# A change to a kernel

A Trainium2 kernel in Tile. Each change is traced through the code before it is run; then its result is given, and at the end why.

## The inputs

From the reference program:

~~~python
D_MODEL = 1024
BATCH = 1
SEQ = 256
DEPTH = 1
N_HEADS = 16
HEAD_DIM = D_MODEL // N_HEADS
ATTN_WIDTH = N_HEADS * HEAD_DIM
CONV_CHANNELS = D_MODEL
CONV_WIDTH = 31
MOBA_BLOCK = 256
MOBA_TOPK = 3
Q_CHUNK = 32
D_FF = 2816
EPS = 1e-6
NEG_INF = -1e30
IN_COLS = 2 * CONV_CHANNELS + 3 * ATTN_WIDTH + 2 * D_MODEL
SPLITS = (
    CONV_CHANNELS,
    2 * CONV_CHANNELS,
    2 * CONV_CHANNELS + ATTN_WIDTH,
    2 * CONV_CHANNELS + 2 * ATTN_WIDTH,
    2 * CONV_CHANNELS + 3 * ATTN_WIDTH,
    2 * CONV_CHANNELS + 3 * ATTN_WIDTH + D_MODEL,
)
kernel_name = 'hybrid_conformer_conv_moba_block'
_drawn_inputs = setup_inputs
def setup_inputs(seed: int = 0) -> dict:
    key = jax.random.key(seed)
    ks = jax.random.split(key, 20)
    L = DEPTH
    f32 = jnp.float32
    def normal(k, shape, fan_in):
        return jax.random.normal(k, shape, f32) * (fan_in ** -0.5)
    def gain(k, n):
        return 1.0 + 0.02 * jax.random.normal(k, (L, n), f32)
    def bias(k, n):
        return 0.02 * jax.random.normal(k, (L, n), f32)
    return {
        'x': jax.random.normal(ks[0], (BATCH, SEQ, D_MODEL), f32),
        'ffn1_norm': gain(ks[1], D_MODEL),
        'ffn1_w_gate': normal(ks[2], (L, D_MODEL, D_FF), D_MODEL),
        'ffn1_w_up': normal(ks[3], (L, D_MODEL, D_FF), D_MODEL),
        'ffn1_w_down': normal(ks[4], (L, D_FF, D_MODEL), D_FF),
        'mix_norm': gain(ks[5], D_MODEL),
        'w_in': normal(ks[6], (L, D_MODEL, IN_COLS), D_MODEL),
        'conv_dw': normal(ks[7], (L, CONV_WIDTH, CONV_CHANNELS), CONV_WIDTH),
        'conv_dw_bias': bias(ks[8], CONV_CHANNELS),
        'conv_ln_gain': gain(ks[9], CONV_CHANNELS),
        'conv_ln_bias': bias(ks[10], CONV_CHANNELS),
        'w_conv_proj': normal(ks[11], (L, CONV_CHANNELS, D_MODEL), CONV_CHANNELS),
        'q_norm': gain(ks[12], HEAD_DIM),
        'k_norm': gain(ks[13], HEAD_DIM),
        'w_attn_proj': normal(ks[14], (L, ATTN_WIDTH, D_MODEL), ATTN_WIDTH),
        'w_out': normal(ks[15], (L, D_MODEL, D_MODEL), D_MODEL),
        'ffn2_norm': gain(ks[16], D_MODEL),
        'ffn2_w_gate': normal(ks[17], (L, D_MODEL, D_FF), D_MODEL),
        'ffn2_w_up': normal(ks[18], (L, D_MODEL, D_FF), D_MODEL),
        'ffn2_w_down': normal(ks[19], (L, D_FF, D_MODEL), D_FF),
    }
def setup_inputs(seed=0):
    import zlib
    import numpy as np
    out = dict(_drawn_inputs(seed))
    spreads = {}
    factors = {'ffn1_norm': 6.046,
     'mix_norm': 6.681,
     'conv_dw_bias': 34.64,
     'conv_ln_gain': 170.547,
     'conv_ln_bias': 174.702,
     'q_norm': 24.936,
     'k_norm': 22.616,
     'ffn2_norm': 28.535}
    for name, (base, spread) in spreads.items():
        noise = np.random.default_rng([zlib.crc32(name.encode()), seed]).standard_normal(out[name].shape)
        drawn = base * np.exp(spread * noise) if base else spread * noise
        out[name] = jnp.asarray(drawn.astype(out[name].dtype))
    for name, factor in factors.items():
        out[name] = (out[name] * factor).astype(out[name].dtype)
    return out
~~~

## The kernel

This version passes the check below.

~~~python
from contextlib import nullcontext
import numpy as np
import concourse.bacc as bacc
import concourse.bass as bass
import concourse.tile as tile
from concourse import mybir
from concourse.bass_utils import run_bass_kernel_spmd
from concourse.masks import make_causal_mask, make_identity
F32 = mybir.dt.float32
F32R = mybir.dt.float32r
AF = mybir.ActivationFunctionType
ALU = mybir.AluOpType
AX = mybir.AxisListType
P = 128
S = 256
D = 1024
KD = D // P
FF = 2816
KF = FF // P
H = 16
HD = 64
TAPS = 31
EPS = 1e-6
NEG = -1e30
CH = 512
C_GM, C_G2, C_QN, C_KN = 0, 8, 16, 17
C_CB, C_LG, C_LB, C_DW = 18, 26, 34, 42
C_ALL = C_DW + KD * TAPS
KP = 2
RAW_BUFS, HI_BUFS, LO_BUFS = 5, 5, 5
B8_BUFS = 12
SIDE = 1.0, 1.6
PUMP = 3, 3, 3, 4
POOL_LO = 1.0
WARM = 8
LATER = 2
class Build:
    def __init__(self, nc, tc, io, pools):
        self.nc, self.tc, self.io = nc, tc, io
        self.const, self.wp, self.b8p, self.tmp, self.ps = pools
        self.bg = []
        self.share = 0.0
        self.credit = 0.0
        self.side = 0.0
        self.anchor = None
        self.later = []
    def big(self, name, dt=F32):
        return self.b8p.tile([P, 2048], dt, tag="b8", name=name)
    def acc(self):
        return self.ps.tile([P, CH], F32, tag="acc", name="acc", bufs=3)
    def cv(self):
        return self.ps.tile([P, CH], F32, tag="cv", name="cv", bufs=1)
    def tr(self):
        return self.ps.tile([P, CH], F32, tag="tr", name="tr", bufs=2)
    def tr2(self):
        return self.ps.tile([P, 2 * CH], F32, tag="tr2", name="tr2", bufs=1)
    def pump(self, n=1):
        self.credit += n
        with nullcontext():
            while self.credit >= 1 and self.bg:
                try:
                    next(self.bg[0])
                    self.credit -= 1
                except StopIteration:
                    self.bg.pop(0)
        if not self.bg:
            self.credit = 0
    def drain(self):
        while self.bg:
            self.pump(1000)
    def flush(self):
        todo, self.later = self.later, []
        for f in todo:
            f()
    def split(self, raw, hi, lo, pool_lo):
        nc = self.nc
        nc.scalar.copy(hi, raw)
        eng = nc.gpsimd if pool_lo else nc.vector
        ins = eng.tensor_tensor(lo, raw, hi.bitcast(F32), ALU.subtract)
        if not pool_lo:
            self.anchor = ins
    def gemm_first(self, x0, w0, rest, hT):
        nc = self.nc
        acc = [self.cv(), self.tr()]
        hTh, hTl = hT
        ah, al = self.parts(*hT)
        for k in range(KD):
            raw = self.wp.tile([P, KP * CH], F32, tag="raw", name="raw", bufs=RAW_BUFS)
            hi = self.wp.tile([P, KP * CH], F32R, tag="hi", name="hi", bufs=HI_BUFS)
            lo = self.wp.tile([P, KP * CH], F32R, tag="lo", name="lo", bufs=LO_BUFS)
            if k == 0:
                nc.sync.dma_start(x0, self.io["x0"])
                nc.sync.dma_start(raw[:, :CH], w0)
                xk = x0[:, KD:]
            else:
                self.last_dma = nc.sync.dma_start(raw[:, : CH + S], rest[:, k - 1, :])
                xk = raw[:, CH : CH + S]
            g = x0[:, k : k + 1]
            sl = slice(k * S, (k + 1) * S)
            nc.scalar.activation(hTh[:, sl], xk, AF.Copy, scale=g)
            nc.vector.scalar_tensor_tensor(
                hTl[:, sl], xk, g, hTh[:, sl].bitcast(F32), ALU.mult, ALU.subtract
            )
            self.split(raw[:, :CH], hi[:, :CH], lo[:, :CH], False)
            for t in range(2):
                o, st, sp = acc[t], k == 0, k == KD - 1
                nc.tensor.matmul(o, ah(k, t), hi[:, :CH], start=st, stop=False)
                nc.tensor.matmul(o, ah(k, t), lo[:, :CH], start=False, stop=False)
                nc.tensor.matmul(o, al(k, t), hi[:, :CH], start=False, stop=sp)
        return acc
    def gemm(self, w, c, n, kt, ah, al, pump=0, pool=0.0, split_k=None, side=None):
        nc = self.nc
        acc = [self.acc(), self.acc()]
        k0 = 0
        npiece = 0
        sizes = list(split_k) if split_k else []
        while sum(sizes) < kt:
            sizes.append(min(KP, kt - sum(sizes)))
        for kp in sizes:
            raw = self.wp.tile([P, KP * CH], F32, tag="raw", name="raw", bufs=RAW_BUFS)
            hi = self.wp.tile([P, KP * CH], F32R, tag="hi", name="hi", bufs=HI_BUFS)
            lo = self.wp.tile([P, KP * CH], F32R, tag="lo", name="lo", bufs=LO_BUFS)
            self.last_dma = nc.sync.dma_start(
                raw[:, : kp * n].rearrange("p (k n) -> p k n", n=n), w(c, k0, kp)
            )
            self.share += pool
            pool_lo = self.share >= 1.0
            if pool_lo:
                self.share -= 1.0
            self.split(raw[:, : kp * n], hi[:, : kp * n], lo[:, : kp * n], pool_lo)
            for t in range(2):
                o = acc[t][:, :n]
                for j in range(kp):
                    k = k0 + j
                    wh, wl = hi[:, j * n : (j + 1) * n], lo[:, j * n : (j + 1) * n]
                    st, sp = k == 0, k == kt - 1
                    nc.tensor.matmul(o, ah(k, t), wh, start=st, stop=False)
                    nc.tensor.matmul(o, ah(k, t), wl, start=False, stop=False)
                    nc.tensor.matmul(o, al(k, t), wh, start=False, stop=sp)
            k0 += kp
            npiece += 1
            if npiece == LATER:
                self.flush()
            if side is not None:
                self.side += side[1]
                while self.side >= 1:
                    self.side -= 1
                    next(side[0], None)
            self.pump(pump)
        return acc
    def rsqrt_mean(self, ss, n, width):
        nc = self.nc
        ms = self.tmp.tile([P, width], F32, tag=f"ms{width}", name="ms", bufs=2)
        nc.scalar.activation(ms, ss, AF.Copy, bias=EPS, scale=1.0 / n)
        r = self.tmp.tile([P, width], F32, tag=f"rs{width}", name="rs", bufs=4)
        nc.gpsimd.tensor_tensor(r, ms, self.neghalf[:, :width], ALU.pow)
        return r
    def sum_squares(self, x, ss, t, c):
        junk = self.tmp.tile([P, CH], F32, tag="junk", name="junk", bufs=2)
        self.nc.scalar.activation(
            junk, x[:, t * D + c * CH : t * D + (c + 1) * CH], AF.Square,
            accum_out=ss[:, c * 2 + t : c * 2 + t + 1],
        )
    def rms(self, ss):
        s2 = self.tmp.tile([P, 2], F32, tag="ss2", name="ss2", bufs=2)
        self.nc.vector.tensor_tensor(s2, ss[:, 0:2], ss[:, 2:4], ALU.add)
        return self.rsqrt_mean(s2, D, 2)
    def to_T(self, src, hi, lo, k0, n, gain=None):
        nc = self.nc
        ps = self.tr2() if n > 2 else self.tr()
        for j in range(n):
            for t in range(2):
                nc.tensor.transpose(
                    ps[:, j * S + t * P : j * S + (t + 1) * P], src(t, j), self.ident
                )
        return self.split_T(ps, hi, lo, k0, n, gain)
    def split_T(self, ps, hi, lo, k0, nk, gain):
        nc = self.nc
        if gain is None:
            h = hi[:, k0 * S : (k0 + nk) * S]
            ins = nc.scalar.copy(h, ps[:, : nk * S])
            nc.vector.tensor_tensor(
                lo[:, k0 * S : (k0 + nk) * S], ps[:, : nk * S], h.bitcast(F32), ALU.subtract
            )
            return ins
        for j in range(nk):
            g = self.cst[:, gain + k0 + j : gain + k0 + j + 1]
            h = hi[:, (k0 + j) * S : (k0 + j + 1) * S]
            p = ps[:, j * S : (j + 1) * S]
            nc.scalar.activation(h, p, AF.Copy, scale=g)
            nc.vector.scalar_tensor_tensor(
                lo[:, (k0 + j) * S : (k0 + j + 1) * S], p, g, h.bitcast(F32),
                ALU.mult, ALU.subtract,
            )
    @staticmethod
    def parts(hi, lo):
        def ap(x):
            if isinstance(x, list):
                return lambda k, t: x[k // 8][:, (k % 8) * S + t * P : (k % 8) * S + (t + 1) * P]
            return lambda k, t: x[:, k * S + t * P : k * S + (t + 1) * P]
        return ap(hi), ap(lo)
    def ffn(self, wgu, wd, hT, rstd_of, x, emit, tail=None, first=None):
        nc = self.nc
        ah, al = self.parts(*hT)
        aTh = [self.big(f"aTh{i}", F32R) for i in range(3)]
        aTl = [self.big(f"aTl{i}", F32R) for i in range(3)]
        c = 0
        widths = [CH] * (FF // CH) + ([FF % CH] if FF % CH else [])
        off = 0
        rstd = None
        for i, n in enumerate(widths):
            last = i == len(widths) - 1
            if not last:
                if first is not None and i == 0:
                    g = first()
                else:
                    g = self.gemm(wgu, c, n, KD, ah, al)
                c += 1
                u = None
                if rstd is None:
                    if first is not None:
                        u = self.gemm(wgu, c, n, KD, ah, al)
                    rstd = rstd_of()
                sg = []
                for t in range(2):
                    s = self.tmp.tile([P, CH], F32, tag="sg", name="sg", bufs=3)
                    nc.scalar.activation(
                        s[:, :n], g[t][:, :n], AF.Silu, scale=rstd[:, t : t + 1]
                    )
                    sg.append(s)
                if u is None:
                    u = self.gemm(wgu, c, n, KD, ah, al)
                c += 1
                up = [u[t][:, :n] for t in range(2)]
            else:
                g = self.gemm(wgu, c, 2 * n, KD, ah, al)
                c += 1
                sg = []
                for t in range(2):
                    s = self.tmp.tile([P, CH], F32, tag="sg", name="sg", bufs=3)
                    nc.scalar.activation(
                        s[:, :n], g[t][:, :n], AF.Silu, scale=rstd[:, t : t + 1]
                    )
                    sg.append(s)
                up = [g[t][:, n : 2 * n] for t in range(2)]
            av = []
            for t in range(2):
                a = self.tmp.tile([P, CH], F32, tag="av", name="av", bufs=3)
                nc.vector.scalar_tensor_tensor(
                    a[:, :n], up[t], rstd[:, t : t + 1], sg[t][:, :n], ALU.mult, ALU.mult
                )
                av.append(a)
            def transp(av=av, off=off, n=n):
                k = off // P
                self.to_T(
                    lambda t, q: av[t][:, q * P : (q + 1) * P],
                    aTh[k // 8], aTl[k // 8], k % 8, n // P,
                )
            self.later.append(transp)
            off += n
        dh, dl = self.parts(aTh, aTl)
        for c in range(D // CH):
            acc = self.gemm(wd, c, CH, KF, dh, dl)
            for t in range(2):
                emit(t, c, acc[t])
            if tail:
                tail(c)
    def residual_T(self, x_new, ss, hi, lo, gain):
        def transp(c):
            self.to_T(
                lambda t, q: x_new[:, t * D + c * CH + q * P : t * D + c * CH + (q + 1) * P],
                hi, lo, c * 4, 4, gain,
            )
            for t in range(2):
                self.sum_squares(x_new, ss, t, c)
        def tail(c):
            self.later.append(lambda: transp(c))
        return tail
    def conv(self, uT, i):
        nc = self.nc
        cst = self.cst
        acc = self.cv()
        for j in range(TAPS - 1, -1, -1):
            sh = TAPS - 1 - j
            for q in range(2):
                c = 2 * i + q
                w = cst[:, C_DW + c * TAPS + j : C_DW + c * TAPS + j + 1]
                o = acc[:, q * S + sh : (q + 1) * S]
                u = uT[i][:, q * S : (q + 1) * S - sh]
                if sh == 0:
                    nc.vector.tensor_scalar(
                        o, u, w, cst[:, C_CB + c : C_CB + c + 1], ALU.mult, ALU.add
                    )
                else:
                    nc.vector.scalar_tensor_tensor(o, u, w, o, ALU.mult, ALU.add)
            yield 1
        nc.scalar.copy(uT[i], acc)
    def conv_norm(self, yT, ynat):
        nc = self.nc
        for t in range(2):
            for c0 in range(0, KD, 4):
                ps = self.tr()
                for q in range(4):
                    c = c0 + q
                    nc.tensor.transpose(
                        ps[:, q * P : (q + 1) * P],
                        yT[c // 2][:, (c % 2) * S + t * P : (c % 2) * S + (t + 1) * P],
                        self.ident,
                    )
                nc.scalar.copy(ynat[:, t * D + c0 * P : t * D + (c0 + 4) * P], ps)
                yield 1
            st = self.tmp.tile([P, 2, 6], F32, tag="bst", name="bst", bufs=2)
            for c in range(2):
                nc.vector.bn_stats(st[:, c, :], ynat[:, t * D + c * CH : t * D + (c + 1) * CH])
            mv = self.tmp.tile([P, 2], F32, tag="mv", name="mv", bufs=2)
            nc.vector.bn_aggr(mv, st)
            r = self.rsqrt_mean(mv[:, 1:2], 1, 1)
            yield 1
            for c in range(2):
                y = ynat[:, t * D + c * CH : t * D + (c + 1) * CH]
                nc.vector.tensor_scalar(y, y, mv[:, 0:1], r, ALU.subtract, ALU.mult)
            yield 1
    def conv_act(self, ynat, hi, lo, after):
        nc = self.nc
        cst = self.cst
        for c in range(0, KD, 2):
            ps = self.tr()
            for q in range(2):
                for t in range(2):
                    nc.tensor.transpose(
                        ps[:, q * S + t * P : q * S + (t + 1) * P],
                        ynat[:, t * D + (c + q) * P : t * D + (c + q + 1) * P], self.ident,
                    )
            z = self.tmp.tile([P, CH], F32, tag="junk", name="z", bufs=2)
            with self.tc.issue_after(after.ins):
                for q in range(2):
                    nc.scalar.activation(
                        z[:, q * S : (q + 1) * S], ps[:, q * S : (q + 1) * S], AF.Silu,
                        bias=cst[:, C_LB + c + q : C_LB + c + q + 1],
                        scale=cst[:, C_LG + c + q : C_LG + c + q + 1],
                    )
            h = hi[:, c * S : (c + 2) * S]
            nc.scalar.copy(h, z)
            nc.vector.tensor_tensor(lo[:, c * S : (c + 2) * S], z, h.bitcast(F32), ALU.subtract)
    def head_norm(self, acc, rstd, c, dst, gain, rq=None):
        nc = self.nc
        xs = []
        for t in range(2):
            r1 = rstd[:, t : t + 1]
            x = self.tmp.tile([P, CH], F32, tag="sg", name="hx", bufs=3)
            nc.scalar.activation(x, acc[t], AF.Copy, scale=r1)
            sq = self.tmp.tile([P, CH], F32, tag="junk", name="hsq", bufs=2)
            nc.scalar.activation(sq, acc[t], AF.Square, scale=r1)
            ss = self.tmp.tile([P, 8], F32, tag="hss", name="hss", bufs=2)
            nc.vector.tensor_reduce(
                ss, sq.rearrange("p (h d) -> p h d", d=HD), AX.X, ALU.add
            )
            if rq is not None:
                ms = self.tmp.tile([P, 8], F32, tag="ms8", name="ms", bufs=2)
                nc.scalar.activation(ms, ss, AF.Copy, bias=HD * EPS)
                nc.gpsimd.tensor_tensor(rq[:, :, t], ms, self.neghalf, ALU.pow)
                xs.append(x)
                continue
            r = self.rsqrt_mean(ss, HD, 8)
            xn = self.tmp.tile([P, CH], F32, tag="av", name="hxn", bufs=3)
            nc.vector.tensor_tensor(
                xn.rearrange("p (h d) -> p h d", d=HD),
                x.rearrange("p (h d) -> p h d", d=HD),
                r.unsqueeze(2).to_broadcast((P, 8, HD)), ALU.mult,
            )
            xs.append(xn)
        def transp():
            ps = self.tr2()
            for q in range(4):
                for t in range(2):
                    nc.tensor.transpose(
                        ps[:, q * S + t * P : q * S + (t + 1) * P],
                        xs[t][:, q * P : (q + 1) * P], self.ident,
                    )
            k = c * 4
            nc.scalar.activation(
                dst[:, k * S : (k + 4) * S], ps, AF.Copy, scale=self.cst[:, gain : gain + 1]
            )
        self.later.append(transp)
    def attention(self, qT, kT, v, oh, ol, rq):
        nc = self.nc
        state = {}
        def blk(q, t):
            o = q * 3 * P + t * P
            return slice(o, o + (t + 1) * P)
        def score(b):
            both = self.tr2()
            ps = [both[:, :CH], both[:, CH:]]
            for t in range(2):
                for q in range(2):
                    r = slice(q * HD, (q + 1) * HD)
                    nc.tensor.matmul(
                        ps[q][:, t * P : t * P + (t + 1) * P],
                        qT[r, b * S + t * P : b * S + (t + 1) * P],
                        kT[r, b * S : b * S + (t + 1) * P],
                        start=True, stop=True,
                    )
            pr = self.tmp.tile([P, 6 * P], F32, tag="pr", name="pr", bufs=2)
            mx = both[:, 3 * P : 3 * P + 4]
            nb = self.tmp.tile([P, 4], F32, tag="nb", name="nb", bufs=2)
            sums = self.tmp.tile([P, 4], F32, tag="sums", name="sums", bufs=2)
            for q in range(2):
                for t in range(2):
                    i = q * 2 + t
                    nc.vector.tensor_tensor_reduce(
                        pr[:, blk(q, t)], ps[q][:, t * P : t * P + (t + 1) * P],
                        self.mask[:, (1 - t) * P :], 1.0, NEG,
                        ALU.add, ALU.max, mx[:, i : i + 1],
                    )
            f = rq[b // 4].rearrange("p h t -> p (h t)")[:, (b % 4) * 4 : (b % 4) * 4 + 4]
            self.anchor = nc.vector.scalar_tensor_tensor(
                nb, mx, -1.0, f, ALU.mult, ALU.mult
            )
            for q in range(2):
                for t in range(2):
                    i = q * 2 + t
                    nc.scalar.activation(
                        pr[:, blk(q, t)], pr[:, blk(q, t)], AF.Exp, bias=nb[:, i : i + 1],
                        scale=f[:, i : i + 1], accum_out=sums[:, i : i + 1],
                    )
            rs = self.tmp.tile([P, 4], F32, tag="rsum", name="rsum", bufs=2)
            nc.vector.reciprocal(rs, sums)
            for q in range(2):
                for t in range(2):
                    i = q * 2 + t
                    nc.scalar.activation(
                        pr[:, blk(q, t)], pr[:, blk(q, t)], AF.Copy, scale=rs[:, i : i + 1]
                    )
            state[b] = pr
        def flip(b):
            pr = state[b]
            pT = self.tmp.tile([P, 6 * P], F32, tag="pT", name="pT", bufs=2)
            ps = self.tr2()
            for q in range(2):
                for i in range(3):
                    o = (q * 3 + i) * P
                    nc.tensor.transpose(
                        ps[:, q * CH + i * P : q * CH + (i + 1) * P], pr[:, o : o + P], self.ident
                    )
            nc.scalar.copy(
                pT.rearrange("p (q n) -> p q n", q=2),
                ps.rearrange("p (q n) -> p q n", q=2)[:, :, : 3 * P],
            )
            state[b] = pT
        def value(b):
            pT = state.pop(b)
            ps = self.tr()
            for kt in range(2):
                for q in range(2):
                    h = b * 2 + q
                    o = q * 3 * P + kt * 2 * P
                    n = (2 - kt) * P
                    nc.tensor.matmul(
                        ps[q * HD : (q + 1) * HD, kt * P : S],
                        v[:, kt * D + h * HD : kt * D + (h + 1) * HD],
                        pT[:, o : o + n],
                        start=kt == 0, stop=kt == 1, skip_group_check=True,
                    )
            self.last_att = self.split_T(ps, oh, ol, b, 1, None)
        NB = H // 2
        for b in range(NB + 1):
            if b < NB:
                score(b)
                yield 1
            if b > 0:
                flip(b - 1)
                yield 1
                value(b - 1)
                yield 1
    def run(self):
        nc, tc, io = self.nc, self.tc, self.io
        cst = self.cst = self.const.tile([P, C_ALL], F32, name="cst")
        x = self.big("x")
        hTh, hTl = self.big("hTh", F32R), self.big("hTl", F32R)
        def w_of(name, kt, first=0):
            t = io[name]
            def f(c, k0, kp):
                base = (c - first) * P * kt * CH
                a = t[base : base + P * kt * CH].rearrange("(p k n) -> p k n", p=P, n=CH)
                return a[:, k0 : k0 + kp, :]
            return f
        warm = self.const.tile([P, 1], F32, name="warm")
        nc.vector.memset(warm, 0.0)
        nc.scalar.activation(warm, warm, AF.Silu)
        idle = self.const.tile([P, P], F32, name="idle")
        nc.vector.memset(idle, 0.0)
        wps = self.tr()
        for _ in range(WARM):
            nc.tensor.matmul(wps[:, :P], idle, idle, start=True, stop=True)
        x0 = self.const.tile([P, KD + S], F32, name="x0")
        self.neghalf = self.const.tile([P, 8], F32, name="neghalf")
        nc.gpsimd.memset(self.neghalf, -0.5)
        self.ident = self.const.tile([P, P], F32, name="ident")
        make_identity(nc, self.ident)
        self.mask = self.const.tile([P, 2 * P], F32, name="mask")
        nc.gpsimd.memset(self.mask, 0.0)
        make_causal_mask(nc, self.mask[:, P:], mask_val=NEG)
        def ss_tile(name):
            return self.tmp.tile([P, 4], F32, tag="ss", name=name, bufs=2)
        def first():
            return self.gemm_first(
                x0, io["w1f"][: P * CH].rearrange("(p n) -> p n", n=CH),
                io["w1f"][P * CH :].rearrange("(p k n) -> p k n", p=P, n=CH + S), (hTh, hTl),
            )
        ss0 = ss_tile("ss0")
        def rstd_x():
            with tc.issue_after(self.last_dma.ins):
                nc.sync.dma_start(
                    x.rearrange("p (t d) -> p t d", t=2),
                    io["x"].rearrange("(t p) d -> p t d", p=P),
                )
                nc.sync.dma_start(cst, io["cst"])
            for t in range(2):
                for c in range(2):
                    self.sum_squares(x, ss0, t, c)
            return self.rms(ss0)
        x1 = self.big("x1")
        h1h, h1l = self.big("h1h", F32R), self.big("h1l", F32R)
        ss1 = ss_tile("ss1")
        def emit_into(dst, src):
            def emit(t, c, acc):
                sl = slice(t * D + c * CH, t * D + (c + 1) * CH)
                nc.vector.scalar_tensor_tensor(
                    dst[:, sl], acc, 0.5, src[:, sl], ALU.mult, ALU.add
                )
            return emit
        self.ffn(
            w_of("w1gu", KD, first=1), w_of("w1d", KF), (hTh, hTl), rstd_x, x, emit_into(x1, x),
            self.residual_T(x1, ss1, h1h, h1l, C_GM), first=first,
        )
        w_in = w_of("w_in", KD)
        mh, ml = self.parts(h1h, h1l)
        uT = [self.const.tile([P, 2 * S], F32, name=f"uT{i}") for i in range(KD // 2)]
        rstd = None
        ynat = self.const.tile([P, 2 * D], F32, name="ynat")
        for i in range(KD // 2):
            ba = self.gemm(w_in, i, CH, KD, mh, ml, pump=PUMP[0], pool=POOL_LO if i else 0)
            if rstd is None:
                rstd = self.rms(ss1)
            un = []
            for t in range(2):
                s = self.tmp.tile([P, CH], F32, tag="sg", name="sb", bufs=3)
                nc.scalar.activation(
                    s[:, :S], ba[t][:, :S], AF.Sigmoid, scale=rstd[:, t : t + 1]
                )
                u = self.tmp.tile([P, CH], F32, tag="av", name="un", bufs=3)
                nc.vector.scalar_tensor_tensor(
                    u[:, :S], ba[t][:, S:], rstd[:, t : t + 1], s[:, :S], ALU.mult, ALU.mult
                )
                un.append(u)
            def transp(i=i, un=un):
                ps = self.tr()
                for q in range(2):
                    for t in range(2):
                        nc.tensor.transpose(
                            ps[:, q * S + t * P : q * S + (t + 1) * P],
                            un[t][:, q * P : (q + 1) * P], self.ident,
                        )
                nc.scalar.copy(uT[i], ps)
                self.bg.append(self.conv(uT, i))
            self.later.append(transp)
        qT, kT, v = self.big("qT"), self.big("kT"), self.big("v")
        oh, ol = self.big("oh", F32R), self.big("ol", F32R)
        rq = [self.const.tile([P, 8, 2], F32, name=f"rq{c}") for c in range(2)]
        att = self.attention(qT, kT, v, oh, ol, rq)
        cn = 4
        for c in range(2):
            side = (att, SIDE[0]) if c else None
            for dst, gain in ((kT, C_KN), (qT, C_QN)):
                acc = self.gemm(w_in, cn, CH, KD, mh, ml, pump=PUMP[1], pool=POOL_LO, side=side)
                cn += 1
                self.head_norm(acc, rstd, c, dst, gain, rq[c] if gain == C_QN else None)
            acc = self.gemm(w_in, cn, CH, KD, mh, ml, pump=PUMP[1], pool=POOL_LO, side=side)
            cn += 1
            for t in range(2):
                nc.scalar.activation(
                    v[:, t * D + c * CH : t * D + (c + 1) * CH], acc[t], AF.Copy,
                    scale=rstd[:, t : t + 1],
                )
        gates = []
        for g in range(2):
            dst = self.big(f"gate{g}")
            gates.append(dst)
            for c in range(2):
                if g and c:
                    self.bg.append(self.conv_norm(uT, ynat))
                acc = self.gemm(
                    w_in, cn, CH, KD, mh, ml, pump=PUMP[2], pool=POOL_LO, side=(att, SIDE[1])
                )
                cn += 1
                for t in range(2):
                    nc.scalar.activation(
                        dst[:, t * D + c * CH : t * D + (c + 1) * CH], acc[t], AF.Copy,
                        scale=rstd[:, t : t + 1],
                    )
        for _ in att:
            pass
        u2h, u2l = self.big("u2h", F32R), self.big("u2l", F32R)
        gb, ga = gates
        ph, pl = self.parts(oh, ol)
        wb = w_of("w_attn", KD)
        with tc.issue_after(self.last_att.ins):
            for g in (gb, ga):
                for i in range(4):
                    sl = slice(i * CH, (i + 1) * CH)
                    last = nc.scalar.activation(g[:, sl], g[:, sl], AF.Sigmoid)
        for c in range(2):
            acc = self.gemm(wb, c, CH, KD, ph, pl, pump=PUMP[3], pool=POOL_LO)
            if c:
                self.drain()
                self.conv_act(ynat, u2h, u2l, last)
            for t in range(2):
                sl = slice(t * D + c * CH, t * D + (c + 1) * CH)
                nc.vector.tensor_tensor(gb[:, sl], acc[t], gb[:, sl], ALU.mult)
        mTh, mTl = self.big("mTh", F32R), self.big("mTl", F32R)
        ph, pl = self.parts(u2h, u2l)
        wa = w_of("w_conv", KD)
        for c in range(2):
            acc = self.gemm(wa, c, CH, KD, ph, pl)
            for t in range(2):
                sl = slice(t * D + c * CH, t * D + (c + 1) * CH)
                nc.vector.tensor_tensor(ga[:, sl], acc[t], ga[:, sl], ALU.mult)
                nc.vector.tensor_tensor(gb[:, sl], ga[:, sl], gb[:, sl], ALU.add)
            def transp(c=c):
                self.to_T(
                    lambda t, q: gb[:, t * D + c * CH + q * P : t * D + c * CH + (q + 1) * P],
                    mTh, mTl, c * 4, 4,
                )
            self.later.append(transp)
        x2 = self.big("x2")
        h2h, h2l = self.big("h2h", F32R), self.big("h2l", F32R)
        ss2 = ss_tile("ss2t")
        tail = self.residual_T(x2, ss2, h2h, h2l, C_G2)
        ph, pl = self.parts(mTh, mTl)
        wo = w_of("w_out", KD)
        for c in range(2):
            acc = self.gemm(wo, c, CH, KD, ph, pl)
            for t in range(2):
                sl = slice(t * D + c * CH, t * D + (c + 1) * CH)
                nc.vector.tensor_tensor(x2[:, sl], acc[t], x1[:, sl], ALU.add)
            tail(c)
        out = io["out"]
        def emit_out(t, c, acc):
            sl = slice(t * D + c * CH, t * D + (c + 1) * CH)
            o = self.tmp.tile([P, CH], F32, tag="sg", name="ot", bufs=3)
            for i in range(2):
                h = slice(i * S, (i + 1) * S)
                xs = x2[:, t * D + c * CH + i * S : t * D + c * CH + (i + 1) * S]
                nc.vector.scalar_tensor_tensor(o[:, h], acc[:, h], 0.5, xs, ALU.mult, ALU.add)
                nc.sync.dma_start(
                    out[t * P : (t + 1) * P, c * CH + i * S : c * CH + (i + 1) * S], o[:, h]
                )
        self.ffn(
            w_of("w2gu", KD), w_of("w2d", KF), (h2h, h2l), lambda: self.rms(ss2), x2, emit_out
        )
def _pack(cols, kt):
    return np.concatenate(
        [c.reshape(kt, P, c.shape[1]).transpose(1, 0, 2).reshape(-1) for c in cols]
    )
def _chunks(w):
    return [w[:, i : i + CH] for i in range(0, w.shape[1], CH)]
def _gate_up(g, u):
    cols = []
    for i in range(0, FF - FF % CH, CH):
        cols += [g[:, i : i + CH], u[:, i : i + CH]]
    r = FF - FF % CH
    cols.append(np.concatenate([g[:, r:], u[:, r:]], axis=1))
    return _pack(cols, KD)
def kernel(x, ffn1_norm, ffn1_w_gate, ffn1_w_up, ffn1_w_down, mix_norm, w_in,
           conv_dw, conv_dw_bias, conv_ln_gain, conv_ln_bias, w_conv_proj,
           q_norm, k_norm, w_attn_proj, w_out,
           ffn2_norm, ffn2_w_gate, ffn2_w_up, ffn2_w_down):
    x2d = np.asarray(x).reshape(S, D)
    def feat(v):
        return np.asarray(v).reshape(KD, P).T
    def head(v):
        return np.concatenate([np.asarray(v).reshape(HD)] * 2)[:, None]
    dw = np.asarray(conv_dw)[0].reshape(TAPS, KD, P).transpose(2, 1, 0).reshape(P, KD * TAPS)
    cst = np.ascontiguousarray(np.concatenate(
        [feat(mix_norm), feat(ffn2_norm), head(q_norm), head(k_norm),
         feat(conv_dw_bias), feat(conv_ln_gain), feat(conv_ln_bias), dw], axis=1))
    xT = np.ascontiguousarray(x2d.T.reshape(KD, P, S).transpose(1, 0, 2))
    gu1 = _gate_up(np.asarray(ffn1_w_gate)[0], np.asarray(ffn1_w_up)[0])
    w1 = gu1[: P * KD * CH].reshape(P, KD, CH)
    first = np.concatenate([w1[:, 1:], xT[:, 1:]], axis=2)
    wi = np.asarray(w_in)[0]
    sec = [wi[:, i * D : (i + 1) * D] for i in range(7)]
    ca, cb, q, k, v, ga, gb = [_chunks(s) for s in sec]
    ba = [
        np.concatenate([c[i // 2][:, h : h + S] for c in (cb, ca)], axis=1)
        for i in range(4) for h in [(i % 2) * S]
    ]
    order = [*ba, k[0], q[0], v[0], k[1], q[1], v[1], *gb, *ga]
    data = {
        "x": np.ascontiguousarray(x2d),
        "x0": np.ascontiguousarray(np.concatenate([feat(ffn1_norm), xT[:, 0]], axis=1)),
        "w1f": np.concatenate([w1[:, 0].reshape(-1), first.reshape(-1)]),
        "cst": cst,
        "w1gu": gu1[P * KD * CH :],
        "w1d": _pack(_chunks(np.asarray(ffn1_w_down)[0]), KF),
        "w_in": _pack(order, KD),
        "w_conv": _pack(_chunks(np.asarray(w_conv_proj)[0]), KD),
        "w_attn": _pack(_chunks(np.asarray(w_attn_proj)[0]), KD),
        "w_out": _pack(_chunks(np.asarray(w_out)[0]), KD),
        "w2gu": _gate_up(np.asarray(ffn2_w_gate)[0], np.asarray(ffn2_w_up)[0]),
        "w2d": _pack(_chunks(np.asarray(ffn2_w_down)[0]), KF),
    }
    nc = bacc.Bacc("TRN2", target_bir_lowering=False, num_devices=1)
    io = {n: nc.dram_tensor(n, a.shape, F32, kind="ExternalInput").ap() for n, a in data.items()}
    io["out"] = nc.dram_tensor("out", (S, D), F32, kind="ExternalOutput").ap()
    with tile.TileContext(nc, schedule_with_timeline_sim=True) as tc:
        with (
            tc.tile_pool(name="const", bufs=1) as const,
            tc.tile_pool(name="wp", bufs=1) as wp,
            tc.tile_pool(name="b8p", bufs=B8_BUFS) as b8p,
            tc.tile_pool(name="tmp", bufs=2) as tmp,
            tc.tile_pool(name="ps", bufs=1, space=bass.MemoryType.PSUM) as ps,
        ):
            Build(nc, tc, io, (const, wp, b8p, tmp, ps)).run()
    res = run_bass_kernel_spmd(nc, [data], core_ids=[0])
    return res.results[0]["out"].reshape(1, S, D)
~~~

## The check

Each version is built for the chip and then run in the instruction-level simulator with its race detector on. The run must end, and the outputs must be finite and agree with the reference within bounds. A version can fail by a data race, a semaphore race, a deadlock, NaN or inf, wrong values, a read of memory that it has not written, or a refusal by the build. The simulator fills memory that was never written with NaN and refuses most reads of bytes that still belong to an earlier tile. Tile gives a tile its slot at its first write; tiles of one tag take their slots in the order in which the code first writes them, while other ready work may be reordered; a deadlock over slots is found when the kernel is built. The race detector takes semaphore waits and drains, with what follows from them, as order. Queue order serves between TensorE's matmuls and transposes, except in the row-tile case below; on another engine it does not order a compute instruction's write after an earlier compute instruction's read, whatever the distance. It also counts as data races, when nothing orders them, two engines on one PSUM bank and 32-partition quadrant, reads included; two matmuls from different row tiles of one tiling mode into one bank and quadrant; and two Pool instructions in which different Q7 cores both read or both write the same 16 partitions, the cores being counted from each operand's start partition. A wait on an engine's compute instruction covers its earlier compute instructions. Most reads of SBUF or PSUM bytes last written under another tensor's name are refused, padding included.

## Change 1, to the kernel above

~~~diff
--- before.py
+++ after.py
@@ -29,8 +29,13 @@
 KP = 2
 RAW_BUFS, HI_BUFS, LO_BUFS = 5, 5, 5
 B8_BUFS = 12
-SIDE = 1.0, 1.6
-PUMP = 3, 3, 3, 4
+W_IN = [
+    ("u", 0), ("u", 1), ("k", 0), ("q", 0), ("v", 0), ("u", 2), ("k", 1), ("q", 1), ("v", 1),
+    ("u", 3), ("b", 0), ("b", 1), ("a", 0), ("a", 1),
+]
+SIDE = [0] * 5 + [0.75] * 4 + [0.95] * 5
+NORM_AT = "a", 0
+PUMP = 3.5, 4
 POOL_LO = 1.0
 WARM = 8
 LATER = 2
@@ -49,11 +54,9 @@
     def acc(self):
         return self.ps.tile([P, CH], F32, tag="acc", name="acc", bufs=3)
     def cv(self):
-        return self.ps.tile([P, CH], F32, tag="cv", name="cv", bufs=1)
+        return self.ps.tile([P, CH], F32, tag="cv", name="cv", bufs=2)
     def tr(self):
-        return self.ps.tile([P, CH], F32, tag="tr", name="tr", bufs=2)
-    def tr2(self):
-        return self.ps.tile([P, 2 * CH], F32, tag="tr2", name="tr2", bufs=1)
+        return self.ps.tile([P, CH], F32, tag="tr", name="tr", bufs=3)
     def pump(self, n=1):
         self.credit += n
         with nullcontext():
@@ -81,7 +84,7 @@
             self.anchor = ins
     def gemm_first(self, x0, w0, rest, hT):
         nc = self.nc
-        acc = [self.cv(), self.tr()]
+        acc = [self.cv(), self.cv()]
         hTh, hTl = hT
         ah, al = self.parts(*hT)
         for k in range(KD):
@@ -167,13 +170,14 @@
         return self.rsqrt_mean(s2, D, 2)
     def to_T(self, src, hi, lo, k0, n, gain=None):
         nc = self.nc
-        ps = self.tr2() if n > 2 else self.tr()
-        for j in range(n):
-            for t in range(2):
-                nc.tensor.transpose(
-                    ps[:, j * S + t * P : j * S + (t + 1) * P], src(t, j), self.ident
-                )
-        return self.split_T(ps, hi, lo, k0, n, gain)
+        for j in range(0, n, 2):
+            ps = self.tr()
+            for q in range(2):
+                for t in range(2):
+                    nc.tensor.transpose(
+                        ps[:, q * S + t * P : q * S + (t + 1) * P], src(t, j + q), self.ident
+                    )
+            self.split_T(ps, hi, lo, k0 + j, 2, gain)
     def split_T(self, ps, hi, lo, k0, nk, gain):
         nc = self.nc
         if gain is None:
@@ -279,22 +283,23 @@
     def conv(self, uT, i):
         nc = self.nc
         cst = self.cst
-        acc = self.cv()
+        acc = [self.cv()[:, :S], self.cv()[:, :S]]
         for j in range(TAPS - 1, -1, -1):
             sh = TAPS - 1 - j
             for q in range(2):
                 c = 2 * i + q
                 w = cst[:, C_DW + c * TAPS + j : C_DW + c * TAPS + j + 1]
-                o = acc[:, q * S + sh : (q + 1) * S]
+                o = acc[q][:, sh:]
                 u = uT[i][:, q * S : (q + 1) * S - sh]
                 if sh == 0:
-                    nc.vector.tensor_scalar(
-                        o, u, w, cst[:, C_CB + c : C_CB + c + 1], ALU.mult, ALU.add
+                    nc.scalar.activation(
+                        o, u, AF.Identity, bias=cst[:, C_CB + c : C_CB + c + 1], scale=w
                     )
                 else:
                     nc.vector.scalar_tensor_tensor(o, u, w, o, ALU.mult, ALU.add)
             yield 1
-        nc.scalar.copy(uT[i], acc)
+        for q in range(2):
+            nc.scalar.copy(uT[i][:, q * S : (q + 1) * S], acc[q])
     def conv_norm(self, yT, ynat):
         nc = self.nc
         for t in range(2):
@@ -370,17 +375,18 @@
             )
             xs.append(xn)
         def transp():
-            ps = self.tr2()
-            for q in range(4):
-                for t in range(2):
-                    nc.tensor.transpose(
-                        ps[:, q * S + t * P : q * S + (t + 1) * P],
-                        xs[t][:, q * P : (q + 1) * P], self.ident,
-                    )
-            k = c * 4
-            nc.scalar.activation(
-                dst[:, k * S : (k + 4) * S], ps, AF.Copy, scale=self.cst[:, gain : gain + 1]
-            )
+            for j in range(0, 4, 2):
+                ps = self.tr()
+                for q in range(2):
+                    for t in range(2):
+                        nc.tensor.transpose(
+                            ps[:, q * S + t * P : q * S + (t + 1) * P],
+                            xs[t][:, (j + q) * P : (j + q + 1) * P], self.ident,
+                        )
+                k = c * 4 + j
+                nc.scalar.activation(
+                    dst[:, k * S : (k + 2) * S], ps, AF.Copy, scale=self.cst[:, gain : gain + 1]
+                )
         self.later.append(transp)
     def attention(self, qT, kT, v, oh, ol, rq):
         nc = self.nc
@@ -389,26 +395,26 @@
             o = q * 3 * P + t * P
             return slice(o, o + (t + 1) * P)
         def score(b):
-            both = self.tr2()
-            ps = [both[:, :CH], both[:, CH:]]
-            for t in range(2):
+            ps = []
+            for t in range(2):
+                ps.append(self.tr())
                 for q in range(2):
                     r = slice(q * HD, (q + 1) * HD)
                     nc.tensor.matmul(
-                        ps[q][:, t * P : t * P + (t + 1) * P],
+                        ps[t][:, q * (t + 1) * P : (q + 1) * (t + 1) * P],
                         qT[r, b * S + t * P : b * S + (t + 1) * P],
                         kT[r, b * S : b * S + (t + 1) * P],
                         start=True, stop=True,
                     )
             pr = self.tmp.tile([P, 6 * P], F32, tag="pr", name="pr", bufs=2)
-            mx = both[:, 3 * P : 3 * P + 4]
+            mx = ps[0][:, 2 * P : 2 * P + 4]
             nb = self.tmp.tile([P, 4], F32, tag="nb", name="nb", bufs=2)
             sums = self.tmp.tile([P, 4], F32, tag="sums", name="sums", bufs=2)
-            for q in range(2):
-                for t in range(2):
+            for t in range(2):
+                for q in range(2):
                     i = q * 2 + t
                     nc.vector.tensor_tensor_reduce(
-                        pr[:, blk(q, t)], ps[q][:, t * P : t * P + (t + 1) * P],
+                        pr[:, blk(q, t)], ps[t][:, q * (t + 1) * P : (q + 1) * (t + 1) * P],
                         self.mask[:, (1 - t) * P :], 1.0, NEG,
                         ALU.add, ALU.max, mx[:, i : i + 1],
                     )
@@ -435,17 +441,14 @@
         def flip(b):
             pr = state[b]
             pT = self.tmp.tile([P, 6 * P], F32, tag="pT", name="pT", bufs=2)
-            ps = self.tr2()
             for q in range(2):
+                ps = self.tr()
                 for i in range(3):
                     o = (q * 3 + i) * P
                     nc.tensor.transpose(
-                        ps[:, q * CH + i * P : q * CH + (i + 1) * P], pr[:, o : o + P], self.ident
-                    )
-            nc.scalar.copy(
-                pT.rearrange("p (q n) -> p q n", q=2),
-                ps.rearrange("p (q n) -> p q n", q=2)[:, :, : 3 * P],
-            )
+                        ps[:, i * P : (i + 1) * P], pr[:, o : o + P], self.ident
+                    )
+                nc.scalar.copy(pT[:, q * 3 * P : (q + 1) * 3 * P], ps[:, : 3 * P])
             state[b] = pT
         def value(b):
             pT = state.pop(b)
@@ -538,10 +541,12 @@
         uT = [self.const.tile([P, 2 * S], F32, name=f"uT{i}") for i in range(KD // 2)]
         rstd = None
         ynat = self.const.tile([P, 2 * D], F32, name="ynat")
-        for i in range(KD // 2):
-            ba = self.gemm(w_in, i, CH, KD, mh, ml, pump=PUMP[0], pool=POOL_LO if i else 0)
-            if rstd is None:
-                rstd = self.rms(ss1)
+        qT, kT, v = self.big("qT"), self.big("kT"), self.big("v")
+        oh, ol = self.big("oh", F32R), self.big("ol", F32R)
+        rq = [self.const.tile([P, 8, 2], F32, name=f"rq{c}") for c in range(2)]
+        att = self.attention(qT, kT, v, oh, ol, rq)
+        gates = []
+        def conv_in(i, ba):
             un = []
             for t in range(2):
                 s = self.tmp.tile([P, CH], F32, tag="sg", name="sb", bufs=3)
@@ -553,7 +558,7 @@
                     u[:, :S], ba[t][:, S:], rstd[:, t : t + 1], s[:, :S], ALU.mult, ALU.mult
                 )
                 un.append(u)
-            def transp(i=i, un=un):
+            def transp():
                 ps = self.tr()
                 for q in range(2):
                     for t in range(2):
@@ -564,40 +569,33 @@
                 nc.scalar.copy(uT[i], ps)
                 self.bg.append(self.conv(uT, i))
             self.later.append(transp)
-        qT, kT, v = self.big("qT"), self.big("kT"), self.big("v")
-        oh, ol = self.big("oh", F32R), self.big("ol", F32R)
-        rq = [self.const.tile([P, 8, 2], F32, name=f"rq{c}") for c in range(2)]
-        att = self.attention(qT, kT, v, oh, ol, rq)
-        cn = 4
-        for c in range(2):
-            side = (att, SIDE[0]) if c else None
-            for dst, gain in ((kT, C_KN), (qT, C_QN)):
-                acc = self.gemm(w_in, cn, CH, KD, mh, ml, pump=PUMP[1], pool=POOL_LO, side=side)
-                cn += 1
-                self.head_norm(acc, rstd, c, dst, gain, rq[c] if gain == C_QN else None)
-            acc = self.gemm(w_in, cn, CH, KD, mh, ml, pump=PUMP[1], pool=POOL_LO, side=side)
-            cn += 1
+        def scaled(dst, c, acc):
             for t in range(2):
                 nc.scalar.activation(
-                    v[:, t * D + c * CH : t * D + (c + 1) * CH], acc[t], AF.Copy,
+                    dst[:, t * D + c * CH : t * D + (c + 1) * CH], acc[t], AF.Copy,
                     scale=rstd[:, t : t + 1],
                 )
-        gates = []
-        for g in range(2):
-            dst = self.big(f"gate{g}")
-            gates.append(dst)
-            for c in range(2):
-                if g and c:
-                    self.bg.append(self.conv_norm(uT, ynat))
-                acc = self.gemm(
-                    w_in, cn, CH, KD, mh, ml, pump=PUMP[2], pool=POOL_LO, side=(att, SIDE[1])
-                )
-                cn += 1
-                for t in range(2):
-                    nc.scalar.activation(
-                        dst[:, t * D + c * CH : t * D + (c + 1) * CH], acc[t], AF.Copy,
-                        scale=rstd[:, t : t + 1],
-                    )
+        for cn, (what, c) in enumerate(W_IN):
+            if (what, c) == NORM_AT:
+                self.bg.append(self.conv_norm(uT, ynat))
+            acc = self.gemm(
+                w_in, cn, CH, KD, mh, ml, pump=PUMP[0], pool=POOL_LO if cn else 0,
+                side=(att, SIDE[cn]),
+            )
+            if rstd is None:
+                rstd = self.rms(ss1)
+            if what == "u":
+                conv_in(c, acc)
+            elif what == "k":
+                self.head_norm(acc, rstd, c, kT, C_KN)
+            elif what == "q":
+                self.head_norm(acc, rstd, c, qT, C_QN, rq[c])
+            elif what == "v":
+                scaled(v, c, acc)
+            else:
+                if c == 0:
+                    gates.append(self.big(f"gate_{what}"))
+                scaled(gates[-1], c, acc)
         for _ in att:
             pass
         u2h, u2l = self.big("u2h", F32R), self.big("u2l", F32R)
@@ -610,7 +608,7 @@
                     sl = slice(i * CH, (i + 1) * CH)
                     last = nc.scalar.activation(g[:, sl], g[:, sl], AF.Sigmoid)
         for c in range(2):
-            acc = self.gemm(wb, c, CH, KD, ph, pl, pump=PUMP[3], pool=POOL_LO)
+            acc = self.gemm(wb, c, CH, KD, ph, pl, pump=PUMP[1], pool=POOL_LO)
             if c:
                 self.drain()
                 self.conv_act(ynat, u2h, u2l, last)
@@ -695,7 +693,8 @@
         np.concatenate([c[i // 2][:, h : h + S] for c in (cb, ca)], axis=1)
         for i in range(4) for h in [(i % 2) * S]
     ]
-    order = [*ba, k[0], q[0], v[0], k[1], q[1], v[1], *gb, *ga]
+    sections = {"u": ba, "k": k, "q": q, "v": v, "a": ga, "b": gb}
+    order = [sections[what][c] for what, c in W_IN]
     data = {
         "x": np.ascontiguousarray(x2d),
         "x0": np.ascontiguousarray(np.concatenate([feat(ffn1_norm), xT[:, 0]], axis=1)),
~~~

### Trace

1. The hunks, in order.
- Constants: `W_IN` sets a new chunk order; `SIDE` is per chunk; `NORM_AT = "a", 0`; `PUMP = 3.5, 4`.
- PSUM tags: `cv` 1 to 2 bufs, `tr` 2 to 3, `tr2` removed.
- `gemm_first`: both accumulators come from `cv`.
- `to_T`: pairs of k-tiles, one `tr` tile each.
- `conv`: two `cv` tiles; the first tap moves to ScalarE; two closing copies.
- `head_norm.transp`: two `tr` tiles instead of one `tr2`.
- `score`: one `tr` tile per `t`, holding both `q`; `mx` moves to `ps[0][:, 256:260]`; the reduce loop order is swapped.
- `flip`: one `tr` tile and one copy per `q`.
- `run`: `qT, kT, v, oh, ol, rq, att` declared earlier; one loop over `W_IN`; `PUMP[1]` for `w_attn`.
- Host: `order` follows `W_IN`.

2. PSUM space. `acc` 3 + `cv` 2 + `tr` 3 = 8 tiles of 512 fp32, one 2 KiB bank each. The old sum was 3 + 1 + 2 + 2 = 8. It fits exactly. SBUF tiles keep their sizes.

3. `gemm_first`. Both `cv` slots are taken; Silu reads them after `u = self.gemm(...)` (tag `acc`) and `rstd_of()`. The next `cv` writes belong to `conv`, far later, so no slot cycle forms.

4. `to_T`. n is 4, or `n // P` = 2 for the last FFN chunk (FF % CH = 256), so it is always even. For n = 4, j = 0, 2 call `split_T(ps, hi, lo, k0 + j, 2, gain)`, which reads `ps[:, :512]`, all written by four transposes. The gain column `gain + k0 + j` equals the old index. With `k % 8` = 0 or 4, `k0 + j + 2` is at most 8, inside 2048 columns. The dropped return value had no user.

5. `conv`. `acc[q]` is 256 columns of its own bank. At j = 30, sh = 0: ScalarE writes `Identity(w*u + bias)` in fp32 to PSUM, the same value as the old mult/add, over all 256 columns. At j = 29, VectorE reads and writes `acc[q][:, 1:]` against `u` columns 0..255; at j = 0, sh = 30, both are 226 long. One tensor input is in PSUM, which is legal. ScalarE and VectorE touch one tile through read-after-write, so Tile places a wait. The closing copies write `uT[i]` after VectorE's reads of it, a tracked dependence. `pump` advances only `bg[0]`, so conv i finishes its copies before conv i+1 writes `cv`.

6. Background order. Each gemm has 4 pieces (KD = 8, KP = 2), so 14 credits per chunk; `flush` runs at piece 2, before that piece's pump. Each conv needs 31. conv0 is appended in chunk 1, conv1 in chunk 2, conv2 in chunk 6, conv3 (u3 at chunk 9) in chunk 10, piece 2. `NORM_AT` is chunk 12, so `conv_norm` queues behind conv3 and reads finished `uT`. `drain()` precedes `conv_act`.

7. Attention pacing against its inputs. The generator runs score0, score1, flip0, value0, score2, flip1, value1, score3, flip2, value2, score4 (step 11), flip3, value3, score5, flip4, value4 (step 16). Chunks 5 to 8 add 0.75 per piece, three steps each, at pieces 2, 3 and 4.
- score0 at chunk 5: k0's transposes were flushed in chunk 3, q0's in chunk 4, `rq[0]` was written after chunk 3, and v0 after chunk 4.
- score4 is step 11, chunk 8 piece 3. k1 was flushed in chunk 7 and q1 in chunk 8 piece 2. `rq[1]` was written after chunk 7. In time.
- value4 needs v1, written after chunk 8. Chunk 9 at 0.95 gives steps 13 to 15 (0.95, 1.9, 1.85, 1.8); step 16 falls in chunk 10. value3 reads heads 6 and 7, columns 384..512, from v0.
No read precedes its write.

8. `head_norm.transp`. For c = 1, k = 4 and 6 write `dst[:, 1024:1536]` and `[1536:2048]`, reading `xs[t]` blocks `j + q` = 0..3, the old layout. The deferred `xs` tiles (tags `sg`, `av`, 3 bufs) are read in the next gemm's flush, before the next epilogue allocates from these tags.

9. `score` indices. `ps[0]`: q = 0 writes 0:128, q = 1 writes 128:256, `mx` sits at 256:260. `ps[1]`: 0:256 and 256:512. The reduces read the same ranges, the mask slices have 128 and 256 columns, and `i = q * 2 + t` still matches `f`. Each matmul has `start=True, stop=True`, so clearing the written-bits costs no data. All four `mx` columns are written before `nb` reads them.

10. `score` banks against row tiles. The operands are `qT[r, ...]` and `kT[r, ...]` with `r = slice(q * HD, (q + 1) * HD)`. q = 0 starts at partition 0, q = 1 at partition 64, K = 64 each. The Trainium skill, "TensorE: Matmul & The Clock Gate", says the row tile position follows the operands' start partition. So q = 0 and q = 1 are different row tiles of one tiling mode. Both have M = 128 and write all four quadrants.
The old code wrote `ps[q]`, with `ps = [both[:, :CH], both[:, CH:]]`: one bank per row tile. The new code writes `ps[t][:, q * (t + 1) * P : ...]`. For b = 0, t = 0, the matmul from rows 0..63 writes columns 0:128, and the next, from rows 64..127, writes columns 128:256 of the same bank.
Does anything order the pair? Both are TensorE instructions in adjacent lines with no other engine between them. Tile gives such a pair queue order only, and the check does not accept queue order across row tiles. The second matmul's waits concern DMA-free inputs written earlier by ScalarE, and none follows from the first matmul's completion. The Trainium skill, "PSUM — Partial Sum Buffer", states that different row tiles must not access one bank at once, that disjoint columns do not help, and that software must synchronise them. The race stands, and repeats for t = 1 and every b.

11. `flip`. Transposes of full 128-partition blocks fill 0:384 of a bank per q, and the copy reads exactly that range into `pT[:, q*384:(q+1)*384]`, the old layout. `value` is unchanged: its two q are column tiles in different quadrants.

12. `tr` slots. `score` holds two, `conv_norm` and flushes take one at a time, each released by readers written directly after. With three slots in program order, no cycle appears.

13. `b8` slots, 12. Live in the `W_IN` loop: x1, h1h, h1l, kT, qT, v, oh, ol, two gates = 10; x, hT and aT tiles are released once FFN1's reads end. kT precedes qT in first write, as it did earlier. Gates: "b" then "a" gives `gb, ga = gates`, matching the host `sections`.

14. Weighing. Space, slots, pacing and indices close. The one fault is step 10, present on every schedule, first met at score(0) during chunk 5, with nothing failing earlier. The forecast is a data race on a PSUM bank between two row-tile matmuls.

Verdict before the run: it fails with a data race (chance of passing: 4 in 100).

### Result

The version failed with a data race.

~~~text
PsumBankConflict: PSUM bank conflict (core 0): PE WRITE(tr_2197) and the earlier PE WRITE(tr_2197) both use PSUM bank 2, partitions 0-31, and nothing orders them: the earlier instruction is PE instruction #1149 and engine PE is only synchronized with PE instructions through #1118. PSUM collision: two Tensor Engine matmuls from different row tiles (stationary operands at SBUF partitions 0 and 64, tiling mode 64x128) write the same PSUM bank quadrant (partitions 0-127 and 0-127) without ordering. The PE array runs different row tiles of one tiling mode concurrently; on trn2 this is NRT error 1004 (PSUM_COLLISION) at 4 or more fp32 columns per matmul and silently wrong sums at 1-2 columns.
Prior Instruction I-2198 :  PE Matmult out=[dt.float32@tr_2197_set:[[512, 128], [1, 128]]] in=[dt.float32@kT_1541_set:[[2048, 64], [1, 128]], dt.float32@qT_1540_set:[[2048, 64], [1, 128]]] start_tensor_calc=True stop_tensor_calc=True tile_size=(64, 128) tile_position=(0, 0) 
Current Instruction I-2199 :  PE Matmult out=[dt.float32@tr_2197_set+128:[[512, 128], [1, 128]]] in=[dt.float32@kT_1541_set+131072:[[2048, 64], [1, 128]], dt.float32@qT_1540_set+131072:[[2048, 64], [1, 128]]] start_tensor_calc=True stop_tensor_calc=True tile_size=(64, 128) tile_position=(64, 0)  update:S[PE_49]+=2
~~~

## Trying a fix

Step 10 found it: I-2198 at tile_position (0, 0) and I-2199 at (64, 0) are its q = 0 and q = 1 matmuls for t = 0, both in tr_2197, bank 2. The repair needs one bank per q; both t of one q share a row tile.

~~~diff
--- before.py
+++ after.py
@@ -396,11 +396,10 @@
             return slice(o, o + (t + 1) * P)
         def score(b):
-            ps = []
-            for t in range(2):
-                ps.append(self.tr())
+            ps = [self.tr(), self.tr()]
+            for t in range(2):
                 for q in range(2):
                     r = slice(q * HD, (q + 1) * HD)
                     nc.tensor.matmul(
-                        ps[t][:, q * (t + 1) * P : (q + 1) * (t + 1) * P],
+                        ps[q][:, t * P : t * P + (t + 1) * P],
                         qT[r, b * S + t * P : b * S + (t + 1) * P],
                         kT[r, b * S : b * S + (t + 1) * P],
@@ -408,5 +407,5 @@
                     )
             pr = self.tmp.tile([P, 6 * P], F32, tag="pr", name="pr", bufs=2)
-            mx = ps[0][:, 2 * P : 2 * P + 4]
+            mx = ps[0][:, 3 * P : 3 * P + 4]
             nb = self.tmp.tile([P, 4], F32, tag="nb", name="nb", bufs=2)
             sums = self.tmp.tile([P, 4], F32, tag="sums", name="sums", bufs=2)
@@ -415,5 +414,5 @@
                     i = q * 2 + t
                     nc.vector.tensor_tensor_reduce(
-                        pr[:, blk(q, t)], ps[t][:, q * (t + 1) * P : (q + 1) * (t + 1) * P],
+                        pr[:, blk(q, t)], ps[q][:, t * P : t * P + (t + 1) * P],
                         self.mask[:, (1 - t) * P :], 1.0, NEG,
                         ALU.add, ALU.max, mx[:, i : i + 1],
~~~

Each bank now takes one row tile: t = 0 fills 0:128, t = 1 fills 128:384, and mx at 384:388 of ps[0] overlaps neither. score still holds two of the three tr slots, so PSUM stays at eight banks. A slot's next matmul waits for the VectorE reads. The remaining risk is a fault hidden behind score(0), in the attention pacing or the split conv; the recounted order gives none, so a pass is likely. Chance of passing: 89 in 100.

The patched version passed the check.

The run passed, though it was not made on a chip. It confirms the cause and the whole patch, not each edit by itself. The patch cures the fault by placement and adds no wait as a guard. It gives up the tile per `t` in `score`. With it goes the chance for the t = 0 reduces to run beside the t = 1 matmuls of their own q, which now share their banks. The other matmuls show no further place to mend.

## Why change 1 failed

The rule is in the Trainium skill, "PSUM — Partial Sum Buffer": different row tiles must not access one bank at the same time, and software has to keep them apart. Before the change, `ps = [both[:, :CH], both[:, CH:]]` gave each q, and so each row tile, its own bank.

A chip would be harmed: the same page reports error 1004 at 4 or more fp32 columns per matmul, and these write 128 or 256 (not run).

The trace in hindsight. The forecast was right. Step 10 decided it, with the right pair and the right cause. Step 6 is false in "Each conv needs 31": the closing copies run on a further `next` that ends in `StopIteration` and deducts no credit, but `pump` must still hold one to make that call, so 31 credits alone do not finish a conv. Step 7's pacing counts recompute as written. Step 3's release of `cv`, step 12's "no cycle appears" and step 13's release of x, hT and aT were asserted rather than traced; the patched version built and passed, which settles space and slot deadlock for it. Step 10's repeat for t = 1 and later b follows from the code but was not reached in the failing run. No second fault was forecast, and the patched version showed none.

To carry over. When a change repacks matmul outputs into PSUM tiles, read each matmul's operand start partition: matmuls from different row tiles of one tiling mode, such as K = 64 slices at partitions 0 and 64, must not write one bank and quadrant on queue order alone, even at disjoint columns.
